# A change to a kernel

A Trainium2 kernel in Tile for eight cores. Each change is traced through the code before it is run; then its result is given, and at the end why.

## The inputs

From the reference program:

~~~python
D_MODEL = 1024
BATCH = 1
SEQ = 2048
DEPTH = 1
GRID_W = 64
CTX_LEN = 256
MLA_HEADS = 8
MLA_NOPE = 64
MLA_ROPE = 32
MLA_V = 64
Q_LORA = 256
KV_LORA = 128
MLA_WIDTH = MLA_HEADS * MLA_V
NA_HEADS = 8
NA_DIM = 64
NA_KR = 8
NA_KC = 16
NA_WIDTH = NA_HEADS * NA_DIM
ROPE_THETA = 10000.0
Q_BLOCK = 128
EPS = 1e-6
KV_SPLITS = (KV_LORA, MLA_ROPE, NA_WIDTH, NA_WIDTH)
Q_SPLITS = (Q_LORA, MLA_WIDTH, NA_WIDTH, NA_WIDTH, D_MODEL, D_MODEL)
KV_COLS = KV_LORA + MLA_ROPE + 2 * NA_WIDTH
IN_WIDTH = KV_COLS + Q_LORA + MLA_WIDTH + 2 * NA_WIDTH + 2 * D_MODEL
kernel_name = "hybrid_mla_natten_gated_dit_layer"
_drawn_inputs = setup_float32
def setup_float32(seed: int = 0) -> dict:
    key = jax.random.key(0)
    ks = jax.random.split(key, 20)
    n = jax.random.normal
    D = D_MODEL
    return {
        "x": n(ks[0], (BATCH, SEQ, D), jnp.float32),
        "c": n(ks[1], (BATCH, D), jnp.float32),
        "ctx": n(ks[2], (BATCH, CTX_LEN, D), jnp.float32),
        "c_ctx": n(ks[3], (D,), jnp.float32),
        "w_mod": n(ks[4], (DEPTH, D, 3 * D), jnp.float32) * (0.5 * D ** -0.5),
        "b_mod": n(ks[5], (DEPTH, 3 * D), jnp.float32) * 0.01,
        "norm_g": 1.0 + 0.05 * n(ks[6], (DEPTH, D), jnp.float32),
        "w_in": n(ks[7], (DEPTH, D, IN_WIDTH), jnp.float32) * D ** -0.5,
        "g_cq": 1.0 + 0.05 * n(ks[8], (DEPTH, Q_LORA), jnp.float32),
        "w_uq": n(ks[9], (DEPTH, Q_LORA, MLA_HEADS * (MLA_NOPE + MLA_ROPE)), jnp.float32) * Q_LORA ** -0.5,
        "g_ckv": 1.0 + 0.05 * n(ks[10], (DEPTH, KV_LORA), jnp.float32),
        "w_ukv": n(ks[11], (DEPTH, KV_LORA, MLA_HEADS * (MLA_NOPE + MLA_V)), jnp.float32) * KV_LORA ** -0.5,
        "rpb": 0.02 * n(ks[12], (DEPTH, NA_HEADS, 2 * NA_KR - 1, 2 * NA_KC - 1), jnp.float32),
        "w_oa": n(ks[13], (DEPTH, MLA_WIDTH, D), jnp.float32) * MLA_WIDTH ** -0.5,
        "w_ob": n(ks[14], (DEPTH, NA_WIDTH, D), jnp.float32) * NA_WIDTH ** -0.5,
        "w_out": n(ks[15], (DEPTH, D, D), jnp.float32) * D ** -0.5,
        "final_g": 1.0 + 0.05 * n(ks[16], (D,), jnp.float32),
    }
def setup_float32(seed=0):
    import zlib
    import numpy as np
    out = dict(_drawn_inputs(seed))
    spreads = {}
    factors = {'ctx': 6.11,
     'c_ctx': 2.781,
     'b_mod': 8.0,
     'norm_g': 8.0,
     'g_cq': 8.0,
     'w_uq': 6.605,
     'g_ckv': 8.0,
     'rpb': 64.0}
    for name, (base, spread) in spreads.items():
        noise = np.random.default_rng([zlib.crc32(name.encode()), seed]).standard_normal(out[name].shape)
        drawn = base * np.exp(spread * noise) if base else spread * noise
        out[name] = __import__('jax').numpy.asarray(drawn.astype(out[name].dtype))
    for name, factor in factors.items():
        out[name] = (out[name] * factor).astype(out[name].dtype)
    return out
def setup_inputs():
    return {k: jnp.asarray(v).astype(jnp.bfloat16) for k, v in setup_float32(0).items()}
~~~

## The kernel

This version passes the check below. Parts that the changes do not touch are left out, as marked.

~~~python
import contextlib
import ml_dtypes
import numpy as np
import concourse.bass as bass
import concourse.tile as tile
from concourse import mybir
from concourse.libnrt import PhysicalAddress, get_dma_mask_from_physical, logical_to_physical_core_id
F32, F16, BF = mybir.dt.float32, mybir.dt.float16, mybir.dt.bfloat16
AX = mybir.AxisListType
OP = mybir.AluOpType
AF = mybir.ActivationFunctionType
G8 = [list(range(8))]
ALL = ("core_a", "core_b", "hbm")
NEG = -1.0e30
C_CKV, C_KB, C_VB, C_CQ, C_ZA, C_QB, C_ZB, C_GA, C_GB = 0, 160, 672, 1184, 1440, 1952, 2464, 2976, 4000
def input_shard_spec():
    return {
        "x": (None, ALL, None),
        "ctx": (None, ALL, None),
        "w_mod": (None, None, ALL),
        "b_mod": (None, ALL),
        "rpb": (None, ALL, None, None),
    }
def to_rank0(logical, node):
    src = logical_to_physical_core_id(logical, node, trn_type="TRN2")
    dst = logical_to_physical_core_id(logical - logical % 8, node, trn_type="TRN2")
    return PhysicalAddress.from_phys(dst), get_dma_mask_from_physical(src, dst)
def rope_tables():
# ... lines 29 to 32 left out
    for r in range(8):
        t = r * 256 + np.arange(256)
        pos = np.stack([t // 64, t % 64])
        for p in range(32):
            h, b, j = p // 16, (p % 16) // 8, p % 8
            ang = (pos[h].astype(np.float32) * np.float32(freqs[j])).astype(np.float64)
            c, s = np.cos(ang), np.sin(ang) * (-1.0 if b == 0 else 1.0)
            kt[r, p, :256], kt[r, 32 + p, :256] = c, s
            kt[r, p, 256:] = 1.0
# ... lines 42 to 44 left out
def toeplitz_selector():
    e = np.zeros((32, 64, 64), np.float32)
    for kc in range(64):
        for w in range(64):
            o = kc - w + 15
            if 0 <= o < 31:
                e[o, kc, w] = 1.0
    return e
def column_mask():
    w = np.arange(64)
    c0 = np.clip(w - 8, 0, 48)
    kc = np.arange(64)
    ok = (kc[None, :] >= c0[:, None]) & (kc[None, :] < c0[:, None] + 16)
    return np.where(ok, 0.0, NEG).astype(np.float32)
def kernel(tc: tile.TileContext, ins: dict, outs: list) -> None:
# ... lines 60 to 66 left out
    quar_d = nc.inline_tensor(np.tile(np.eye(32, dtype=np.float32), (4, 4)), name="quarter")
# ... lines 68 to 70 left out
    def weave(*streams):
        units = []
        for si, (lst, lo, hi) in enumerate(streams):
            n = len(lst)
            units += [(lo + (hi - lo) * (i + 0.5) / n, si, i, f) for i, f in enumerate(lst)]
        for u in sorted(units, key=lambda u: u[:3]):
            u[3]()
    with contextlib.ExitStack() as es:
        ms = contextlib.ExitStack()
        EN = mybir.EngineType
        ms.enter_context(tc.manual_schedule(engines={EN.PE, EN.Pool, EN.Activation, EN.DVE}))
        cst = es.enter_context(tc.sbuf_pool(name="cst", bufs=1))
        w8 = es.enter_context(tc.sbuf_pool(name="w8", bufs=8))
        act = es.enter_context(tc.sbuf_pool(name="act", bufs=1))
        dr = es.enter_context(tc.tile_pool(name="dr", bufs=1, space=bass.MemoryType.DRAM))
# ... lines 86 to 92 left out
        def fill(shape, dt=F32):
            return ps_f.tile(shape, dt, name="f", tag="f")
        def side(shape, dt=F32):
            return ps_t.tile(shape, dt, name="st", tag="t")
        def after(dma, other):
            tc.add_manual_dep(
                dma.ins, other.ins.name,
                mybir.DependencyInfo(mybir.DependencyClass.Sync, mybir.DependencyReason.DATA), reason="DMA turn")
        turn, lag = [], [5]
        def queued(d, dep=None):
            if dep is not None:
                after(d, dep)
            if len(turn) >= lag[0]:
                after(d, turn[-lag[0]])
            turn.append(d)
        def loadw(name, c0, n, pool=None, dep=None):
            t = wp.tile([128, 8, n], BF, name=name) if pool is None else pool.tile([128, 8, n], BF, name="w8", tag="w8")
            for h in range(0, 8, 4):
                queued(nc.sync.dma_start(out=t[:, h : h + 4, :], in_=w_in[:, h : h + 4, c0 : c0 + n]), dep)
            return t
        sm = cst.tile([16, 128], BF, name="sm")
        sv = cst.tile([11, 128], BF, name="sv")
        sg = cst.tile([3, 128], BF, name="sg")
        idbf = cst.tile([128, 128], BF, name="idbf")
        id16 = cst.tile([128, 128], F16, name="id16")
        xt = act.tile([128, 2, 1024], BF, name="xt")
        ct = wp.tile([32, 1024], BF, name="ct")
        wm = wp.tile([128, 8, 384], BF, name="wm")
        rpbs = cst.tile([15, 31], BF, name="rpbs")
        sel = wp.tile([32, 64, 64], BF, name="sel")
        cmask = cst.tile([64, 64], F32, name="cmask")
        def row(ap):
            return ap.rearrange("(r f) -> r f", f=128)
        wmv = ins["w_mod"][0].rearrange("(k p) c -> p k c", p=128)
        epst = cst.tile([128, 1], F32, name="epst")
        nc.vector.memset(epst[:], 1e-6)
        pre = cst.tile([128, 2], F32, name="pre")
# ... lines 130 to 144 left out
        ones_bf = cst.tile([128, 512], BF, name="ones_bf")
        nc.vector.memset(ones_bf[:], 1.0)
        ones16 = cst.tile([128, 128], F16, name="ones16")
        nc.vector.memset(ones16[:], 1.0)
        mhalf = cst.tile([128, 3], F32, name="mhalf")
        nc.vector.memset(mhalf[:], -0.5)
        ssq = cst.tile([128, 3], F32, name="ssq")
        nc.vector.memset(ssq[:], 1.0)
        qT = act.tile([128, 2048], F16, name="qT")
        kT = act.tile([128, 2048], F16, name="kT")
        kTc = act.tile([128, 256], F16, name="kTc")
        V = act.tile([128, 18, 65], BF, name="V")
        nc.vector.memset(V[:, :, 64:65], 2.0)
        rpbT = cst.tile([32, 15], BF, name="rpbT")
# ... lines 159 to 163 left out
        def warm(n):
            p = fill([128, 512])
            for i in range(n):
                nc.tensor.matmul(p[:], ones_bf[:, 0:128], ones_bf[:], start=True, stop=True)
# ... lines 168 to 171 left out
        junk = wp.tile([128, 1024], BF, name="junk")
        junk2 = wp.tile([128, 1024], BF, name="junk2")
        th = cst.tile([128, 16], F32, name="th")
        sil = cst.tile([128, 16], F32, name="sil")
        sch = cst.tile([128, 2, 16], F16, name="sch")
# ... lines 177 to 180 left out
        rstd = cst.tile([128, 3], F32, name="rstd")
# ... lines 182 to 188 left out
        smt = cst.tile([128, 14], F32, name="smt")
        dg = cst.tile([128, 3, 128], F16, name="dg")
# ... lines 191 to 198 left out
        rstc = cst.tile([128, 1], F32, name="rstc")
# ... lines 200 to 203 left out
        modl = cst.tile([128, 3, 2], F32, name="modl")
# ... lines 205 to 208 left out
        ma = cst.tile([128, 8, 6], F32, name="ma")
# ... lines 210 to 217 left out
        wkr = wp.tile([128, 8, 64], BF, name="wkr")
# ... lines 219 to 226 left out
        for k in range(0, 8, 2):
            p = fill([128, 2, 256])
            for j in range(2):
                kc = slice((k + j) * 128, (k + j + 1) * 128)
                for t in range(2):
                    nc.tensor.matmul(
                        p[:, j, t * 128 : (t + 1) * 128], xt[:, t, kc], dg[:, t, :], start=True, stop=True
                    )
                xps.append(p[:, j, :])
        for k in range(8):
            nc.tensor.matmul(cxp[:, k, :], ct[:, k * 128 : (k + 1) * 128], dg[0:32, 2, 0:32], start=True, stop=True)
# ... lines 238 to 241 left out
        sa = cst.tile([128, 2, 8], F32, name="sa")
        ss_ = cst.tile([128, 2, 8], F32, name="ss_")
# ... lines 244 to 252 left out
        hT = act.tile([128, 8, 288], F16, name="hT")
        cxs = wp.tile([128, 8, 32], F32, name="cxs")
        def evac(kk, on_dve):
            if on_dve:
                nc.vector.tensor_scalar(
                    hT[:, kk, 0:256], xps[kk], sa[:, 0, kk : kk + 1], ss_[:, 0, kk : kk + 1], OP.mult, OP.add)
            else:
                nc.scalar.activation(
                    hT[:, kk, 0:256], xps[kk], AF.Identity, scale=sa[:, 0, kk : kk + 1], bias=ss_[:, 0, kk : kk + 1])
# ... lines 262 to 271 left out
        rpk = wp.tile([64, 288], F32, name="rpk")
        queued(nc.sync.dma_start(
            out=rpk[:], in_=ropek_d[bass.ds(pid, 1), :, :].rearrange("o p t -> (o p) t")), mod_sent)
        Wkb = loadw("Wkb", C_KB, 512, w8, mod_sent)
        wuqs = wp.tile([128, 2, 8, 96], BF, name="wuqs")
        queued(nc.sync.dma_start(
            out=wuqs[:], in_=ins["w_uq"][0].rearrange("(k p) (h c) -> p k h c", p=128, h=8)), mod_sent)
        wukv = wp.tile([128, 8, 128], BF, name="wukv")
        queued(nc.sync.dma_start(out=wukv[:], in_=ins["w_ukv"][0].rearrange("p (h c) -> p h c", h=8)), mod_sent)
        rpq = wp.tile([128, 2, 256], F32, name="rpq")
        queued(nc.sync.dma_start(
            out=rpq[:], in_=ropeq_d[bass.ds(pid, 1), :, :, :].rearrange("o p a t -> (o p) a t")), mod_sent)
        for t, d in ((rpbs, ins["rpb"][0, 0]), (sel, sel_d[:, :, :]), (cmask, mask_d[:, :])):
            queued(nc.sync.dma_start(out=t[:], in_=d), mod_sent)
        Wqb = loadw("Wqb", C_QB, 512, w8, mod_sent)
        lag[0] = 3
        Wvb = loadw("Wvb", C_VB, 512, w8, mod_sent)
        wuq = wp.tile([128, 2, 1024], BF, name="wuq")
        for k in range(2):
# ... lines 291 to 301 left out
        def proj(out_ap, W, c0, n, ntok):
            for k in range(8):
                nc.tensor.matmul(out_ap, W[:, k, c0 : c0 + n], hT[:, k, 0:ntok], start=(k == 0), stop=(k == 7))
        kbs = wp.tile([64, 8, 288], F16, name="kbs")
        qbs = wp.tile([64, 8, 256], F16, name="qbs")
        def na_proj(W, dst, n, c):
            p = fill([128, 512])
            proj(p[:, 0:n], W, c * 128, 128, n)
            scl = 0.125 if n == 256 else 1.0
            return lambda: (
                nc.scalar.activation(dst[:, 2 * c, :], p[0:64, 0:n], AF.Copy, scale=scl),
                nc.vector.tensor_scalar(dst[:, 2 * c + 1, :], p[64:128, 0:n], scl, None, op0=OP.mult),
            )
        sq = wp.tile([128, 3, 288], BF, name="sq")
        rk = wp.tile([128, 288], F32, name="rk")
        rq = wp.tile([128, 256], F32, name="rq")
        ckn = wp.tile([128, 288], F16, name="ckn")
        cqn = wp.tile([128, 2, 256], F16, name="cqn")
        ksend = wp.tile([96, 8, 288], F16, name="ksend")
        qsend = wp.tile([96, 8, 256], F16, name="qsend")
        kr1 = wp.tile([32, 288], F32, name="kr1")
        kr2 = wp.tile([32, 288], F32, name="kr2")
        ckp, krp, cqv = fill([128, 512]), fill([128, 512]), fill([128, 2, 256])
        for ts in (slice(0, 256), slice(256, 288)):
            for k in range(8):
                nc.tensor.matmul(ckp[:, ts], Wckv[:, k, 0:128], hT[:, k, ts], start=(k == 0), stop=(k == 7))
        nc.scalar.activation(sq[:, 0, :], ckp[:, 0:288], AF.Square)
        for j in range(2):
            proj(cqv[:, j, :], Wcq, j * 128, 128, 256)
        nc.scalar.activation(sq[:, 1:3, 0:256], cqv[:], AF.Square)
        nrm, nrq = side([128, 512]), side([128, 512])
        nc.tensor.matmul(nrm[:, 0:288], ones_bf[:, 0:128], sq[:, 0, :], start=True, stop=True)
        nc.scalar.activation(rk[:], nrm[:, 0:288], AF.Ln, scale=1.0 / 128, bias=epst[:])
        for k in range(8):
# ... lines 336 to 339 left out
        for j in range(2):
            nc.tensor.matmul(nrq[:, 0:256], ones_bf[:, 0:128], sq[:, 1 + j, 0:256], start=(j == 0), stop=(j == 1))
        nc.scalar.activation(rq[:], nrq[:, 0:256], AF.Ln, scale=1.0 / 256, bias=epst[:])
        nc.scalar.activation(rk[:], rk[:], AF.Exp, scale=-0.5)
# ... lines 344 to 363 left out
        SCL = float(96.0 ** -0.5)
        def upq(c0):
            p = fill([128, 2, 256])
            for j in range(2):
                for k in range(2):
                    nc.tensor.matmul(
                        p[:, j, :], wuq[:, k, c0 + j * 128 : c0 + j * 128 + 128], cqn[:, k, :], start=(k == 0), stop=(k == 1))
            return p
        def upk(h):
            p = fill([128, 512])
            for e in range(2):
                nc.tensor.matmul(
                    p[e * 64 : e * 64 + 64, 0:288], wukv[:, h + e, 0:64], ckn[:], start=True, stop=True)
            nc.scalar.copy(ksend[0:64, h, :], p[0:64, 0:288])
            nc.vector.tensor_copy(ksend[0:64, h + 1, :], p[64:128, 0:288])
        q1 = wp.tile([128, 2, 256], F32, name="q1")
        q2 = wp.tile([128, 2, 256], F32, name="q2")
        for h in range(0, 4, 2):
            upk(h)
        for i, (c0, qq) in enumerate(((512, q1), (768, q2))):
            nc.vector.tensor_tensor(
                qq[:], upq(c0)[:], rpq[:, i, :].unsqueeze(1).to_broadcast([128, 2, 256]), op=OP.mult)
# ... lines 386 to 392 left out
        for e in range(4):
            es_ = slice(e * 32, e * 32 + 32)
            (nc.gpsimd if e == 0 else nc.vector).tensor_tensor(q4[64:96, :, e, :], q1[es_, :, :], q2[es_, :, :], op=OP.add)
        for h in range(4, 8, 2):
            upk(h)
        tb2 = wp.tile([128, 14, 64], BF, name="tb2")
        def toep(hf):
            bp = fill([64, 32, 16])
            for kc in range(32):
                nc.tensor.matmul(bp[:, kc, 0:15], sel[:, hf * 32 + kc, :], rpbT[:], start=True, stop=True)
            cs = slice(hf * 32, hf * 32 + 32)
            def evac_():
                for par in range(2):
                    d0 = 1 - par
                    nc.vector.tensor_tensor(
                        tb2[par * 64 : par * 64 + 64, :, cs], bp[:, :, d0 : d0 + 14].rearrange("p c d -> p d c"),
                        cmask[:, cs].unsqueeze(1).to_broadcast([64, 14, 32]), op=OP.add)
            return evac_
        bt0 = toep(0)
        with tc.collective(replica_groups=G8, shared_outs=[qT[:], kT[:], kTc[:]], sems=1) as cc:
# ... lines 413 to 425 left out
            cc.wait_inc(s, n, acquire=[qT[:], kT[:], kTc[:]])
        Wza = loadw("Wza", C_ZA, 512, w8, x1_sent)
        Wzb = loadw("Wzb", C_ZB, 512, w8, x1_sent)
        Wgb = [loadw("Wgb", C_GB + j * 512, 512, w8, x1_sent) for j in range(2)]
        Wga = [loadw("Wga", C_GA, 512, w8, x1_sent)]
        vsend = wp.tile([128, 3, 8, 64], BF, name="vsend")
        vbs = wp.tile([128, 3, 8, 64], BF, name="vbs")
        def v_lat(t):
            n = 128 if t < 2 else 32
            vp = fill([128, 512])
            nc.tensor.matmul(vp[0:n, :], ckn[:, t * 128 : t * 128 + n], wukv[:, :, 64:128], start=True, stop=True)
            nc.scalar.copy(vsend[0:n, t, :, :], vp[0:n, :].rearrange("p (h f) -> p h f", h=8))
# ... lines 438 to 461 left out
        NV = [640, 512, 512, 512, 512]
        J0 = [2, 6, 4, 2, 0]
        btab = []
        def build_tables():
            for v in range(5):
                nr = NV[v] // 64
                t = cst.tile([128, NV[v] + 256], BF, name=f"btab{v}")
                nc.gpsimd.memset(t[:, NV[v] :], 0.0)
                tv = t[:, 0 : NV[v]].rearrange("p (r c) -> p r c", c=64)
                if v == 0:
# ... lines 472 to 475 left out
                    nc.gpsimd.tensor_copy(tv[64:128, 8, :], tb2[64:128, 10, :])
                else:
                    nc.gpsimd.tensor_copy(tv[:, :, :], tb2[:, J0[v] : J0[v] + nr, :])
                btab.append(t)
        kbT2 = act.tile([128, 2048], F16, name="kbT")
        qbT2 = act.tile([128, 2048], F16, name="qbT")
        kbTc2 = act.tile([128, 256], F16, name="kbTc")
        kbT, qbT, kbTc = kbT2[0:64, :], qbT2[0:64, :], kbTc2[0:64, :]
        Vn = act.tile([128, 18, 64], BF, name="Vn")
        vcd = dr.tile([8, 32, 64], BF, name="vcd")
        vnd = dr.tile([8, 32, 64], BF, name="vnd")
# ... lines 487 to 490 left out
        def s_stream(qd):
            cols = qT[:, qd * 512 : (qd + 1) * 512]
            mx = xtmp.tile([128, 4, 5], F32, name="mxa", bufs=2)
            mla[qd] = [mx, None, None]
            def main(i, o):
                s = fill([128, 512])
                nc.tensor.matmul(
                    s[:], cols[:, i * 128 : (i + 1) * 128], kT[:, o * 512 : o * 512 + 512], start=True, stop=True)
                nc.vector.tensor_reduce(mx[:, i, o : o + 1], s[:], axis=AX.X, op=OP.max)
            def ctxp(i2):
                s = fill([128, 512])
                for j in range(2):
                    i = i2 * 2 + j
                    nc.tensor.matmul(
                        s[:, j * 256 : j * 256 + 256], cols[:, i * 128 : (i + 1) * 128], kTc[:, :], start=True, stop=True)
                nc.vector.tensor_reduce(
                    mx[:, i2 * 2 : i2 * 2 + 2, 4], s[:].rearrange("p (i k) -> p i k", i=2), axis=AX.X, op=OP.max)
            us = [lambda i=i, o=o: main(i, o) for i in range(4) for o in range(4)]
            us += [lambda i2=i2: ctxp(i2) for i2 in range(2)]
            return us
        s0 = s_stream(0)
        weave((s0[:9], 0.0, 1.0), ([lambda t=t: v_nb(t) for t in range(3)], 0.0, 1.0))
        outs2 = [V[:], vcd[:], qbT, kbT, kbTc, Vn[:], vnd[:]]
        with tc.collective(replica_groups=G8, shared_outs=outs2, sems=1) as cc:
# ... lines 515 to 543 left out
        tmp = es.enter_context(tc.sbuf_pool(name="tmp", bufs=2, reuse_waits="tile"))
        Wga.append(loadw("Wga", C_GA + 512, 512, w8))
        def loadrows(ap):
            t = w8.tile([128, 4, 1024], BF, name="w8", tag="w8")
            for h in range(2):
                queued(nc.sync.dma_start(
                    out=t[:, 2 * h : 2 * h + 2, :], in_=ap[h * 256 : h * 256 + 256, :].rearrange("(k p) c -> p k c", p=128)))
            return t
# ... lines 552 to 554 left out
        fg = cst.tile([128, 512], BF, name="fg")
# ... lines 556 to 559 left out
        fgq = cst.tile([128, 256], BF, name="fgq")
# ... lines 561 to 564 left out
        quar = cst.tile([128, 128], F32, name="quar")
        queued(nc.sync.dma_start(out=quar[:], in_=quar_d[:, :]))
        half = cst.tile([128, 128], F32, name="half")
# ... lines 568 to 571 left out
        szT = late.tile([128, 2, 4, 256], BF, name="szT")
        tg = late.tile([128, 2, 8, 256], F16, name="tg")
        zlate = []
        def gate_z(br, W, c):
            p = fill([128, 2, 256])
            for j in range(2):
                proj(p[:, j, :], W, (c * 2 + j) * 128, 128, 256)
            tz = tmp.tile([128, 512], F32, name="tz", bufs=1)
            pf = p[:].rearrange("p a f -> p (a f)")
            nc.scalar.activation(tz[:], pf, AF.Tanh, scale=0.5)
            zlate.append(lambda: nc.vector.scalar_tensor_tensor(
                szT[:, br, c * 2 : c * 2 + 2, :].rearrange("p a f -> p (a f)"), tz[:], 1.0, pf, OP.add, OP.mult))
        def gate_g(br, W, c):
            p = fill([128, 2, 256])
            for j in range(2):
                proj(p[:, j, :], W[c // 2], ((c % 2) * 2 + j) * 128, 128, 256)
            nc.scalar.activation(
                tg[:, br, c * 2 : c * 2 + 2, :].rearrange("p a f -> p (a f)"),
                p[:].rearrange("p a f -> p (a f)"), AF.Tanh, scale=0.5)
        gbc = cst.tile([128, 1024], F32, name="gbc")
        gd = tmp.tile([128, 8, 128], F16, name="gd", bufs=1)
        gh = cst.tile([128, 8], F32, name="gh")
# ... lines 594 to 597 left out
        def gate_bc(hf):
            gp = fill([128, 512])
            for j in range(4):
                nc.tensor.matmul(gp[:, j * 128 : (j + 1) * 128], ones16[:], gd[:, hf * 4 + j, :], start=True, stop=True)
            nc.scalar.copy(gbc[:, hf * 512 : hf * 512 + 512], gp[:])
        def gate_fold(i):
            hs = slice((i % 2) * 512, (i % 2) * 512 + 512)
            w = wout[i // 8][:, (i // 2) % 4, hs]
            nc.gpsimd.tensor_tensor(w, w, gbc[:, hs], op=OP.mult)
        osA = act.tile([64, 3, 8, 64], BF, name="osA")
        orA = act.tile([64, 3, 8, 64], BF, name="orA")
        osL = act.tile([32, 2, 8, 64], BF, name="osL")
        orL = act.tile([32, 2, 8, 64], BF, name="orL")
        osB = act.tile([128, 2, 8, 64], BF, name="osB")
        orB = act.tile([128, 2, 8, 64], BF, name="orB")
        yB = late.tile([128, 8, 256], BF, name="yB")
        na = {}
        def na_geom(i):
            R, c = i % 8, i // 8
            p_ = 2 * R + c
            var = {0: 1, 1: 2, 14: 3, 15: 4}.get(p_, 0)
            t0 = {0: 0, 1: 0, 14: 12, 15: 12}.get(p_, p_ - 2)
            return R, c, p_, var, t0, NV[var]
        def na_s(i, part):
            if part == 0:
                for e in range(2):
                    na[i + e] = [fill([128, 512]), None]
            else:
                for e in range(2):
                    na[i + e][1] = fill([128, 512])
# ... lines 628 to 638 left out
            for e in range(2):
                R, c, p_, var, t0, nw = na_geom(i + e)
                n = nw + 256
                if part == 0:
                    lg = tmp.tile([128, 896], F32, name="lg", bufs=3)
                    mx = tmp.tile([128, 2], F32, name="mx", bufs=3)
# ... lines 645 to 651 left out
                nm = tmp.tile([128, 1], F32, name="nm", bufs=3)
                nc.vector.tensor_scalar(nm[:], mx[:, 1:2], -1.0, None, op0=OP.mult)
                na[i + e] = [lg, nm]
        def na_e(i):
            n = na_geom(i)[5] + 256
            lg, nm = na[i]
            pr = tmp.tile([128, 896], BF, name="pr", bufs=3)
            rs = tmp.tile([128, 1], F32, name="rs", bufs=5)
            nc.scalar.activation(pr[:, 0:n], lg[:, 0:n], AF.Exp, bias=nm[:], accum_out=rs[:])
            na[i] = [pr, rs]
        def na_t(i):
            R, c, p_, var, t0, nw = na_geom(i)
            pr, rs = na[i]
            nt = nw // 128
            tp = fill([128, 7, 128], BF)
            for j in range(nt + 2):
                nc.tensor.transpose(tp[:, j, :], pr[:, j * 128 : (j + 1) * 128], idbf[:])
            pt = tmp.tile([128, 7, 128], BF, name="pt")
            nc.scalar.copy(pt[:, 0 : nt + 2, :], tp[:, 0 : nt + 2, :])
            na[i] = [pt, rs]
        def na_v(i):
            R, c, p_, var, t0, nw = na_geom(i)
            pt, rs = na.pop(i)
            nt = nw // 128
            on = fill([128, 64])
            for j in range(nt + 2):
                vt = t0 + j if j < nt else 16 + j - nt
                nc.tensor.matmul(on[:], pt[:, j, :], Vn[:, vt, :], start=(j == 0), stop=(j == nt + 1))
            ri = tmp.tile([128, 1], F32, name="ri")
            nc.vector.reciprocal(ri[:], rs[:])
            nc.vector.tensor_scalar(osB[:, c, R, :], on[:], ri[:], 0.5, OP.mult, OP.mult)
        def na_stream(lo, hi):
            us = []
            def unit(f, i):
                if lo <= i < hi:
                    us.append(lambda: f(i))
            for i in range(lo, hi + 4, 2):
                unit(lambda i: na_s(i, 0), i)
                unit(na_v, i - 4)
                unit(na_t, i - 2)
                unit(lambda i: na_s(i, 1), i)
                unit(na_v, i - 3)
                unit(na_t, i - 1)
# ... lines 695 to 697 left out
        def fin(qd):
            mx = mla[qd][0]
            m1 = tmp.tile([128, 4], F32, name="m1")
            nc.vector.tensor_reduce(m1[:], mx[:], axis=AX.X, op=OP.max)
            m16 = tmp.tile([128, 4], F16, name="m16")
            nc.vector.tensor_scalar(m16[:], m1[:], -1.0 / 256, None, op0=OP.mult)
            mt = fill([128, 512])
            for i in range(4):
                nc.tensor.matmul(
                    mt[:, i * 128 : (i + 1) * 128], m16[:, i : i + 1].to_broadcast([128, 128]), id16[:],
                    start=True, stop=True)
            nc.vector.tensor_copy(qT[96:97, qd * 512 : (qd + 1) * 512], mt[96:97, :])
        def t_stream(qd):
            cols = qT[:, qd * 512 : (qd + 1) * 512]
            st_ = {}
            def score(kt):
                st = side([128, 512])
                lk = kT[:, kt * 128 : (kt + 1) * 128] if kt < 16 else kTc[:, (kt - 16) * 128 : (kt - 15) * 128]
                nc.tensor.matmul(st[:], lk, cols, start=True, stop=True)
                pt = tmp.tile([128, 512], BF, name="pta", bufs=4)
                nc.scalar.activation(pt[:], st[:], AF.Exp)
                st_[kt] = pt
            def value(kt):
                if kt == 0:
                    mla[qd][1] = ps_o.tile([128, 4, 65], F32, name="oacc", tag="o")
                o_ = mla[qd][1]
                pt = st_.pop(kt)
                for i in range(4):
                    nc.tensor.matmul(
                        o_[:, i, :], pt[:, i * 128 : (i + 1) * 128], V[:, kt, :],
                        start=(kt == 0 and i == 0), stop=(kt == 17), skip_group_check=True)
                if kt == 17:
                    ri = tmp.tile([128, 4], F32, name="ria")
                    nc.vector.reciprocal(ri[:], o_[:, :, 64])
                    ov = osA[:, qd, :, :].rearrange("t (i e) f -> t i e f", e=2)
                    for e in range(2):
                        mark["os"] = nc.vector.tensor_tensor(
                            ov[:, :, e, :], o_[e * 64 : e * 64 + 64, :, 0:64],
                            ri[e * 64 : e * 64 + 64, :].unsqueeze(2).to_broadcast([64, 4, 64]), op=OP.mult)
            def step(k):
                if k < 18:
                    score(k)
                if k >= 2:
                    value(k - 2)
            return [lambda k=k: step(k) for k in range(20)]
        def t_half(h):
            cols = qT[:, 1536:2048].rearrange("p (r h t) -> p h r t", r=8, h=2)[:, h, :, :]
            st_ = {}
            def score(j):
                st = side([128, 2, 256])
                for e in range(2):
                    kt = 2 * j + e
                    lk = kT[:, kt * 128 : (kt + 1) * 128] if kt < 16 else kTc[:, (kt - 16) * 128 : (kt - 15) * 128]
                    nc.tensor.matmul(
                        st[:, e, :].rearrange("p (r t) -> p r t", r=8), lk, cols, start=True, stop=True)
                pt = tmp.tile([128, 2, 256], BF, name="pta", bufs=4)
                nc.scalar.activation(pt[:], st[:], AF.Exp)
                st_[j] = pt
            def value(j):
                if j == 0:
                    st_["o"] = ps_o.tile([128, 2, 65], F32, name="oacc", tag="o") if h == 0 else fill([128, 2, 65])
                o_ = st_["o"]
                pt = st_.pop(j)
                for e in range(2):
                    kt = 2 * j + e
                    for i in range(2):
                        nc.tensor.matmul(
                            o_[:, i, :], pt[:, e, i * 128 : (i + 1) * 128], V[:, kt, :],
                            start=(kt == 0 and i == 0), stop=(kt == 17), skip_group_check=True)
                if j == 8:
                    ri = tmp.tile([128, 2], F32, name="ria")
                    nc.vector.reciprocal(ri[:], o_[:, :, 64])
                    ov = osL[:, h, :, :].rearrange("t (i e) f -> t i e f", e=4)
                    for e in range(4):
                        mark["os"] = nc.vector.tensor_tensor(
                            ov[:, :, e, :], o_[e * 32 : e * 32 + 32, :, 0:64],
                            ri[e * 32 : e * 32 + 32, :].unsqueeze(2).to_broadcast([32, 2, 64]), op=OP.mult)
            def step(k):
                if k < 9:
                    score(k)
                if k >= 2:
                    value(k - 2)
            return [lambda k=k: step(k) for k in range(11)]
        def send_back(src, dst, c, i):
            n = tail.remote_dma_broadcast_einops(
                dst[:, c, :, :], src[:, c, :, :], remote_sem=tail.sems[i], rearrange="R p S f -> S p R f")
            tail.wait_inc(tail.sems[i], n, acquire=[dst[:, c, :, :]])
        def exchange_back(src, dst, c):
            with tc.collective(replica_groups=G8, shared_outs=[dst[:, c, :, :]], sems=1) as cc:
                n = cc.remote_dma_broadcast_einops(
                    dst[:, c, :, :], src[:, c, :, :], remote_sem=cc.sems[0], rearrange="R p S f -> S p R f")
                cc.wait_inc(cc.sems[0], n, acquire=[dst[:, c, :, :]])
        def b_stream(c):
            oz = tmp.tile([128, 4, 128], BF, name="ozb", bufs=2)
            cs = slice(c * 128, (c + 1) * 128)
            def tr():
                tp = fill([128, 4, 128], BF)
                sv = orB[:, c, :, :].rearrange("p h f -> p (h f)")
                for j in range(4):
                    nc.tensor.transpose(tp[:, j, :], sv[:, j * 128 : (j + 1) * 128], idbf[:])
                nc.vector.tensor_tensor(oz[:], tp[:], szT[:, 1, :, cs], op=OP.mult)
            def mm(j4):
                p = fill([128, 4, 128])
                for j in range(4):
                    jj = j4 * 4 + j
                    for k in range(4):
                        nc.tensor.matmul(
                            p[:, j, :], wob[:, k, jj * 128 : (jj + 1) * 128], oz[:, k, :], start=(k == 0), stop=(k == 3))
                nc.vector.scalar_tensor_tensor(
                    yB[:, j4 * 4 : j4 * 4 + 4, cs], tg[:, 1, j4 * 4 : j4 * 4 + 4, cs], 1.0, p[:], OP.add, OP.mult)
            return [tr] + [lambda j=j: mm(j) for j in range(2)]
        def o_stream(b_):
            big = b_ < 3
            nt = 64 if big else 32
            t0 = b_ * 64 if big else 192 + (b_ - 3) * 32
            nj = 128 // nt
            wd = 1024 // nj
            ts = slice(t0, t0 + nt)
            src = orA[:, b_, :, :] if big else orL[:, b_ - 3, :, :]
            fgt, sel_ = (fg, half) if big else (fgq, quar)
            d = {}
            def u0():
                tp = fill([128, 4, nt], BF)
                sv = src.rearrange("p h f -> p (h f)")
                for j in range(4):
                    nc.tensor.transpose(tp[:, j, :], sv[:, j * 128 : (j + 1) * 128], idbf[0:nt, 0:nt])
                d["oz"] = tmp.tile([128, 4, nt], BF, name=f"oz{nt}")
                nc.vector.tensor_tensor(d["oz"][:], tp[:], szT[:, 0, :, ts], op=OP.mult)
                d["yT"] = tmp.tile([128, 8, nt], BF, name=f"yT{nt}")
            def u1(hf):
                oz, yT = d["oz"], d["yT"]
                p = fill([128, 4, nt])
                for j in range(4):
                    for k in range(4):
                        nc.tensor.matmul(
                            p[:, j, :], woa[:, k, (hf * 4 + j) * 128 : (hf * 4 + j + 1) * 128], oz[:, k, :],
                            start=(k == 0), stop=(k == 3))
                t = tmp.tile([128, 4, nt], F32, name=f"yt{nt}")
                nc.vector.scalar_tensor_tensor(
                    t[:], tg[:, 0, hf * 4 : hf * 4 + 4, ts], 1.0, p[:], OP.add, OP.mult)
                nc.vector.tensor_tensor(yT[:, hf * 4 : hf * 4 + 4, :], t[:], yB[:, hf * 4 : hf * 4 + 4, ts], op=OP.add)
            def u2(part):
                yT = d["yT"]
                if part == 0:
                    d["p"] = fill([128, wd])
                p = d["p"]
                b = t0 % 128
                for k in range(5) if part == 0 else range(5, 9):
                    for j in range(nj):
                        cs = slice(j * wd, j * wd + wd)
                        if k == 0:
                            w, v = idbf[:, b : b + nt], xt[:, t0 // 128, cs]
                        else:
                            w, v = yT[:, k - 1, :], wout[(k - 1) // 4][:, (k - 1) % 4, cs]
                        nc.tensor.matmul(
                            p[j * nt : j * nt + nt, :], w, v, start=(k == 0), stop=(k == 8), tile_position=(0, j * nt))
            def sq():
                jk = tmp.tile([128, wd], BF, name="jk", bufs=1)
                d["so"] = tmp.tile([128, 1], F32, name="so")
                nc.scalar.activation(jk[:], d["p"][:], AF.Square, accum_out=d["so"][:])
            def pf():
                d["pf"] = tmp.tile([128, wd], F32, name="pf", bufs=2)
                nc.vector.tensor_tensor(d["pf"][:], d["p"][:], fgt[:], op=OP.mult)
            def u3():
                sp = fill([128, 1])
                nc.tensor.matmul(sp[:], sel_[:], d["so"][:], start=True, stop=True)
                rv = tmp.tile([128, 1], F32, name="rv")
                nc.vector.tensor_scalar(rv[:], sp[:], 1.0 / 1024, 1e-6, OP.mult, OP.add)
                d["rr"] = tmp.tile([128, 1], F32, name="rr")
                nc.gpsimd.tensor_tensor(d["rr"][:], rv[:], mhalf[:, 0:1], op=OP.pow)
            def res():
                d["res"] = tmp.tile([128, wd], BF, name="res")
                if b_ in (2, 3):
                    mark["res"] = nc.scalar.activation(d["res"][:], d["pf"][:], AF.Copy, scale=d["rr"][:])
                else:
                    mark["res"] = nc.vector.tensor_scalar(d["res"][:], d["pf"][:], d["rr"][:], None, op0=OP.mult)
            def send():
                for arm in tc.SwitchCoreId([EN.Pool], n=256):
                    pa, mask = to_rank0(arm.logical, arm.node_id_4)
                    rank = arm.logical % 8
                    tail.remote_dma(
                        gs[b_][:, rank, :], d["res"][:], remote_sem=tail.sems[3 + b_], pid=pa.pnc, routing_id=pa.rid,
                        dma_engine_mask=mask)
                    if rank == 0:
                        n = sum(bin(to_rank0(arm.logical + k, arm.node_id_4)[1]).count("1") for k in range(8))
                        tail.wait_inc(tail.sems[3 + b_], n, acquire=[gs[b_]])
            def out(late=None, parts=None):
                g = gs[b_]
                ov = outs[0][0].rearrange("(r x) d -> x r d", r=8)
                for j in range(nj) if parts is None else parts:
                    d_ = nc.sync.dma_start(
                        out=ov[ts, :, j * wd : j * wd + wd], in_=g[j * nt : j * nt + nt, :, :])
                    if late is not None:
                        after(d_, mark[late])
            return dict(u0=u0, u10=lambda: u1(0), u11=lambda: u1(1), u20=lambda: u2(0), u21=lambda: u2(1), sq=sq, pf=pf,
                        u3=u3, res=res, send=send, out=out)
        gz = [lambda b=b, W=W, c=c: gate_z(b, W, c) for b, W in ((0, Wza), (1, Wzb)) for c in range(2)]
        gb = [lambda hf=hf: gate_bc(hf) for hf in range(2)]
        gg = [lambda b=b, W=W, c=c: gate_g(b, W, c) for b, W in ((1, Wgb), (0, Wga)) for c in range(4)]
        gf = [lambda k=k: gate_fold(k) for k in range(16)]
        def zpop():
            while zlate:
                zlate.pop(0)()
        weave((s0[9:], 0.0, 0.65), (gz[:3], 0.0, 1.0), ([zpop] * 2, 0.3, 0.95))
        fin(0)
        zpop()
        ms.close()
        ms.enter_context(tc.manual_schedule(engines={EN.PE, EN.Pool}))
        gs = []
        def make_gs():
            for i in range(4):
                g = w8.tile([128, 8, 512], BF, name="w8", tag="w8")
                nc.gpsimd.memset(g[:], 0.0)
                if i < 3:
                    gs.append(g[:])
                else:
                    g2 = g[:].rearrange("p r d -> p (r d)").rearrange("p (h r d) -> p h r d", h=2, r=8)
                    gs.extend([g2[:, 0, :, :], g2[:, 1, :, :]])
        def at(t, f):
            return ([f], t, t)
        def pick(o, names):
            return [o[n] for n in names.split()]
        def run(o, names):
            for n in names.split():
                o[n]()
        o0 = o_stream(0)
        nas = na_stream(0, 16)
        weave(
            at(-0.02, gz[3]), at(-0.01, zpop),
            (t_stream(0), 0.0, 1.06), (t_stream(1), 1.0, 2.06), (t_stream(2), 2.0, 3.0),
            (s_stream(1), -0.06, 0.84), (s_stream(2), 0.94, 1.84), (s_stream(3), 1.9, 2.78),
            at(0.92, lambda: fin(1)), at(1.92, lambda: fin(2)), at(2.88, lambda: fin(3)),
            (nas, 0.0, 2.55), (gb, 0.2, 0.4), (gg, 0.15, 2.6), (gf, 0.9, 1.9),
            at(1.09, lambda: exchange_back(osA, orA, 0)), at(1.63, lambda: exchange_back(osB, orB, 0)),
            at(2.09, lambda: exchange_back(osA, orA, 1)), at(2.58, lambda: exchange_back(osB, orB, 1)),
            at(2.65, make_gs), (b_stream(0), 2.45, 2.6),
            (pick(o0, "u0 u10 u11 u20 u21 sq pf u3 res"), 2.7, 3.0))
        ms.close()
        es.enter_context(tc.manual_schedule(engines={EN.PE, EN.Pool, EN.Activation, EN.DVE}))
        o1, o2, o3, o4 = (o_stream(i) for i in range(1, 5))
        tail = es.enter_context(tc.collective(
            replica_groups=G8, shared_outs=[orA[:, 2, :, :], orL[:, 0, :, :], orL[:, 1, :, :]] + gs, sems=8))
        send_back(osA, orA, 2, 0)
        o0["send"]()
        mid = (b_stream(1) + pick(o1, "u0 u10 u11") + [o0["out"]] + pick(o1, "u20 u21 sq pf u3 res send out")
               + pick(o2, "u0 u10 u11 u20"))
        weave(
            (t_half(0), 0.0, 0.5), at(0.501, lambda: send_back(osL, orL, 0, 1)), (t_half(1), 0.47, 1.0),
            (mid, 0.0, 0.97))
        send_back(osL, orL, 1, 2)
        run(o3, "u0")
        run(o2, "u21 sq pf u3")
        run(o3, "u10 u11")
        run(o2, "res send")
        run(o3, "u20 u21 sq pf u3")
        run(o4, "u0 u10 u11")
        run(o3, "res send")
        o2["out"](None, (0,))
        run(o4, "u20 u21 sq pf u3 res send")
        o2["out"]("res", (1,))
        run(o3, "out")
        run(o4, "out")
~~~

## The check

Each version is built for the chip and then run in the instruction-level simulator with its race detector on. The run must end, and the outputs must be finite and agree with the reference within bounds. A version can fail by a data race, a semaphore race, a deadlock, NaN or inf, wrong values, a read of memory that it has not written, or a refusal by the build. The simulator fills memory that was never written with NaN and refuses most reads of bytes that still belong to an earlier tile. Tile gives a tile its slot at its first write; tiles of one tag take their slots in the order in which the code first writes them, while other ready work may be reordered; a deadlock over slots is found when the kernel is built.

## Change 1, to the kernel above

~~~diff
--- before.py
+++ after.py
@@ -907,7 +907,7 @@
         def make_gs():
             for i in range(4):
                 g = w8.tile([128, 8, 512], BF, name="w8", tag="w8")
-                nc.gpsimd.memset(g[:], 0.0)
+                nc.gpsimd.memset(g[:, 0, 0:1], 0.0)
                 if i < 3:
                     gs.append(g[:])
                 else:
@@ -931,14 +931,14 @@
             at(1.09, lambda: exchange_back(osA, orA, 0)), at(1.63, lambda: exchange_back(osB, orB, 0)),
             at(2.09, lambda: exchange_back(osA, orA, 1)), at(2.58, lambda: exchange_back(osB, orB, 1)),
             at(2.65, make_gs), (b_stream(0), 2.45, 2.6),
-            (pick(o0, "u0 u10 u11 u20 u21 sq pf u3 res"), 2.7, 3.0))
+            (pick(o0, "u0 u10 u11 u20 u21 sq pf u3"), 2.7, 3.0))
         ms.close()
         es.enter_context(tc.manual_schedule(engines={EN.PE, EN.Pool, EN.Activation, EN.DVE}))
         o1, o2, o3, o4 = (o_stream(i) for i in range(1, 5))
         tail = es.enter_context(tc.collective(
             replica_groups=G8, shared_outs=[orA[:, 2, :, :], orL[:, 0, :, :], orL[:, 1, :, :]] + gs, sems=8))
         send_back(osA, orA, 2, 0)
-        o0["send"]()
+        run(o0, "res send")
         mid = (b_stream(1) + pick(o1, "u0 u10 u11") + [o0["out"]] + pick(o1, "u20 u21 sq pf u3 res send out")
                + pick(o2, "u0 u10 u11 u20"))
         weave(
~~~

### Trace

1. The diff, hunk by hunk.
 - Hunk 1, `make_gs`: the Pool memset shrinks from all of `g` ([128, 8, 512] BF, 8192 bytes per partition, tag `w8`) to `g[:, 0, 0:1]`, 2 bytes per partition, for each of four tiles.
 - Hunk 2: `res` leaves the list woven at 2.7 to 3.0. This touches tile `res` and `mark["res"]`.
 - Hunk 3: `o0["send"]()` becomes `run(o0, "res send")`, so `res` is traced after `tail` is entered and after `send_back(osA, orA, 2, 0)`.

2. Is the narrow memset legal? It is a Pool write into SBUF, bf16, starting at element 0 of the tile. The Trainium skill lists memset among GPSIMD's operations and only PSUM is forbidden to it. The operand is legal.

3. Does the narrow write still order the new tile behind the old one? Slots are handed over per tile, and the first write takes the slot. One element is a first write, so the slot must have been released by the earlier weight tile. Each of the four trips has one such write, so the order of first writes in tag `w8` is unchanged.

4. Which bytes of `gs` have a local writer now? For i = 0, 1, 2 only element 0 of row 0 is written. For i = 3 the tile is viewed as two halves of 2048 elements: `gs[3]` keeps element 0, and `gs[4] = g2[:, 1, :, :]` starts at element 2048 and has no local write at all. Before, all 4096 elements of each tile were zeroed.

5. Who else writes them? `tail.remote_dma(gs[b_][:, rank, :], d["res"][:], ..., pid=pa.pnc, ...)`, with `pa` from `to_rank0`, whose target is `logical - logical % 8`. For logical 0, 3 and 7 the target is 0 each time. Core 0 therefore receives rows 0 to 7 of each `gs[b_]`: 8 rows of 512 for b_ = 0 to 2, and 8 rows of 256 for b_ = 3 and 4. That covers it fully, and its `wait_inc` sits under `rank == 0`. Cores 1 to 7 receive nothing in `gs`.

6. Who reads them? `out` issues `nc.sync.dma_start(out=ov[ts, :, j * wd : j * wd + wd], in_=g[j * nt : j * nt + nt, :, :])`. It is not inside the `SwitchCoreId` arm and has no rank condition, so every core runs it. For b_ = 0: nt = 64, nj = 2, wd = 512; trips j = 0 and 1 read partitions 0 to 63 and 64 to 127, all 8 rows by 512. For b_ = 4, four trips of 32 partitions read 8 rows by 256.

7. Could the read on core 3 be covered by something else? For b_ = 0 it reads 4096 elements per partition, of which the tile wrote one locally; the send from core 3 goes to core 0. `shared_outs` includes `gs`, but naming a buffer there stores no data. The remaining 4095 elements hold the bytes of the weight tile that had the slot before. The check refuses most reads of bytes that still belong to an earlier tile, so this read likely fails on cores 1 to 7.

8. Could those stale bytes merely pass as finite values in an output nobody compares? The leftover bytes would be weights, finite numbers, so NaN is not the natural symptom. The ownership rule applies to the read itself, before any comparison. Whether the builder's collective entry re-marks the shared bytes as owned is not printed, which leaves some room.

9. Does moving `res` break its inputs? `d["pf"]` (bufs 2) and `d["rr"]` are made by `pf` and `u3` inside the earlier weave; `res` for b_ = 0 now follows before any `o1` unit. `o1`'s `pf` would take the second `pf` buffer. No later tile of these tags displaces them first.

10. Does the move break the send or the mark? `run` executes `res` and then `send`, so `d["res"]` is written before it is read. `mark["res"]` is read only by `o2["out"]("res", (1,))`, after later `res` calls have overwritten it. `res` for b_ = 0 runs on DVE, now among the manually scheduled engines. Nothing it needs waits on `send`, so no cycle appears.

11. Weighing: the moved `res` is sound, and core 0's gather is complete. The fault met first is `o0["out"]` on cores 1 to 7, reading rows that no write of the new tile ever filled, on every schedule. The forecast is a refused read of another tile's leftover bytes.

Verdict before the run: it reads memory that it has not written, or goes out of bounds (chance of passing: 14 in 100).

### Result

The version read memory that it had not written, or went out of bounds.

~~~text
concourse.bass_interp.WorkerFailure: Worker process crashed during simulation: 5 (exit code 1)
Worker 5 raised RuntimeError: Attempt to read data for sbuf tensor w8_2329 (id: 283) accessed memory that's potentially conflicting with
- w8_576 (line 109, id: 70)
~~~

## Trying a fix

Step 7 found this fault. Worker 5, a core that receives nothing in `gs`, reads `w8_2329`, a `make_gs` tile; `w8_576` from line 109 is likely a `loadw` weight tile. The memset must again cover all four tiles, because `out` runs on every core.

~~~diff
--- before.py
+++ after.py
@@ -908,5 +908,5 @@
             for i in range(4):
                 g = w8.tile([128, 8, 512], BF, name="w8", tag="w8")
-                nc.gpsimd.memset(g[:, 0, 0:1], 0.0)
+                nc.gpsimd.memset(g[:], 0.0)
                 if i < 3:
                     gs.append(g[:])
~~~

Each core now writes all 4096 elements per partition of every `gs` tile, both halves of the fourth included, so `out` finds no bytes of a weight tile. First writes in tag `w8` keep their order and the space total is unchanged. The move of `res` stays: `pf` and `rr` have been written by then, and `send` still follows it. A fault of that move, hidden so far, is the remaining risk and looks small. Chance of passing: 93 in 100.

The patched version passed the check.

The run confirms that the full memset closes the refused read and that `res` may be traced after `tail` is entered. The move ran to the end only together with that memset, and the patched version was not run on a chip. The patch cures the fault: every byte that `out` reads now has a writer on each core. It gives up the first hunk, the narrow memset, and keeps the move of `res`.

## Why change 1 failed

The rule that decides the case is the check's own: most reads of bytes that still belong to an earlier tile are refused, and this DMA's read of `gs` is one of them. Before the change, `nc.gpsimd.memset(g[:], 0.0)` protected `out` on the cores that the gather does not target, which stored zeros. On a chip, with the narrow memset, those cores would store leftover bytes in their own outputs, while core 0's gathered rows would be complete. Whether the others' outputs count is not printed.

The trace in hindsight. Step 7 decided it, resting on steps 4 to 6, which hold. Step 8 left open whether the collective's entry re-marks the `shared_outs` bytes as owned; the refusal settles that it does not cover this read. Step 11 called the moved `res` sound, and the patched version, which keeps that move, passed.

To carry over. When a memset of a gather buffer is narrowed, list for each core who writes every byte that core later reads; a one-element write claims the slot but fills only that element on cores the gather does not target.
